# A change to a kernel

A Trainium2 kernel in Tile for eight cores. Each change is traced through the code before it is run; then its result is given, and at the end why.

## The inputs

From the reference program:

~~~python
D_MODEL = 1024
BATCH = 1
SEQ = 1024
DEPTH = 2
N_A = DEPTH // 2
N_B = DEPTH - N_A
MEM_LEN = 256
MEM_HEADS = 4
MEM_DH = D_MODEL // (2 * MEM_HEADS)
MEM_WIDTH = MEM_HEADS * MEM_DH
GLA_HEADS = 4
GLA_DV = D_MODEL // (2 * GLA_HEADS)
GLA_DK = GLA_DV // 2
GLA_QK = GLA_HEADS * GLA_DK
GLA_V = GLA_HEADS * GLA_DV
GLA_RANK = 16
GLA_TAU = 16.0
GLA_CHUNK = 64
NSA_HEADS = 8
NSA_GROUPS = 2
NSA_HPG = NSA_HEADS // NSA_GROUPS
NSA_DH = D_MODEL // (2 * NSA_HEADS)
NSA_WIDTH = NSA_HEADS * NSA_DH
KV_WIDTH = NSA_GROUPS * NSA_DH
CMP_BLOCK = 32
CMP_STRIDE = 16
CMP_HIDDEN = 256
SEL_BLOCK = 64
SEL_TOPN = 16
WINDOW = 512
Q_BLOCK = 128
FFN_DIM = ((8 * D_MODEL // 3 + 127) // 128) * 128
CONV_WIDTH = 3
EPS = 1e-6
A_PROJ = 2 * GLA_QK + 2 * GLA_V + GLA_RANK + MEM_WIDTH
B_PROJ = NSA_WIDTH + 3 * NSA_HEADS + MEM_WIDTH
SHARED_KV_PROJ = 6 * KV_WIDTH
kernel_name = 'yoco_gla_nsa_hybrid'
F32 = jnp.float32
~~~

The reference program's inputs, by name, type and shape, before any split over the cores:

~~~text
x: bfloat16 [1, 1024, 1024]
mem: bfloat16 [1, 256, 1024]
g_mix: bfloat16 [2, 1024]
g_ffn: bfloat16 [2, 1024]
g_mem: bfloat16 [2, 1024]
w_mem_kv: bfloat16 [2, 1024, 1024]
w_up: bfloat16 [2, 1024, 5632]
conv_w: bfloat16 [2, 3, 2816]
conv_b: bfloat16 [2, 2816]
w_down: bfloat16 [2, 2816, 1024]
a_w_in: bfloat16 [1, 1024, 2064]
a_w_alpha: bfloat16 [1, 16, 256]
a_b_alpha: bfloat16 [1, 256]
a_g_head: bfloat16 [1, 128]
a_w_out: bfloat16 [1, 1024, 1024]
g_kv: bfloat16 [1024]
w_kv: bfloat16 [1024, 768]
pe_k: bfloat16 [32, 64]
pe_v: bfloat16 [32, 64]
w_ck1: bfloat16 [2048, 256]
w_ck2: bfloat16 [256, 64]
w_cv1: bfloat16 [2048, 256]
w_cv2: bfloat16 [256, 64]
b_w_in: bfloat16 [1, 1024, 1048]
b_w_out: bfloat16 [1, 1024, 1024]
g_final: bfloat16 [1024]
~~~

## The kernel

This version passes the check below. Parts that the changes do not touch are left out, as marked.

~~~python
import math
import numpy as np
import ml_dtypes
import concourse.bass as bass
from concourse import mybir
# ... lines 6 to 11 stand in the diff
G8 = [list(range(8))]
NEG = -1e30
EPS = 1e-6
# ... lines 15 to 71 left out
def kernel(tc, ins, outs):
# ... lines 73 to 82 left out
    MT = [(0, 128), (128, 128), (256, 96)]
# ... lines 84 to 89 left out
    ):
        def psum(name, dt=F32, n=512):
            return pp.tile([128, n], dt, name=name, tag="ps")
        def big(name, shape, tag="u", bufs=6, dt=HF):
            return bp.tile(shape, dt, name=name, tag=tag, bufs=bufs)
        def load(dst, src, eng=None):
            return (eng or nc.sync).dma_start(out=dst, in_=src)
# ... lines 97 to 101 left out
        vecA = ctile("vecA", [36, 128])
        nc.gpsimd.memset(vecA[:], 0.0)
        grow = ctile("grow", [16, 128])
        load(grow[:], ins["g_mix"].rearrange("l (k p) -> (l k) p", p=128), nc.scalar)
        xt = [big(f"xt{H}", [128, 4, 1024], dt=BF) for H in range(2)]
        xr = ins["x"][0].rearrange("(h i p) d -> h p i d", h=2, p=128)
        for i2 in range(2):
            load(xt[0][:, 2 * i2:2 * i2 + 2, :], xr[0][:, 2 * i2:2 * i2 + 2, :])
        walpha = ctile("walpha", [16, 128])
        load(walpha[:, 0:64], ins["a_w_alpha"][0], nc.scalar)
# ... lines 112 to 117 stand in the diff
        load(wA[:, :, 256:320], awin[:, :, bass.ds(pid * 64 + 1024, 64)])
        load(wA[:, :, 0:64], awin[:, :, bass.ds(hh * 64, 64)])
        load(wA[:, :, 64:128], awin[:, :, bass.ds(hh * 64 + 256, 64)])
        small = ctile("small", [128, 16], F32)
        load(small[:], tab["small"][:])
# ... lines 123 to 129 stand in the diff
        wM = [big(f"wM{l}", [128, 8, 192], dt=BF) for l in range(2)]
        def load_wm(l):
            src = ins["w_mem_kv"][l].rearrange("(k p) c -> p k c", p=128)
# ... lines 133 to 139 left out
        load(vec[67:68, 0:64], ins["a_g_head"][:])
        wO = []
        for l, nm in ((0, "a_w_out"), (1, "b_w_out")):
# ... lines 143 to 153 left out
        for mt, (o, m) in enumerate(MT):
# ... lines 155 to 160 left out
        ones = ctile("ones", [128, 128])
# ... lines 162 to 165 left out
        halfc = cp.tile([128, 8], F32, name="halfc")
# ... lines 167 to 173 left out
        for H in range(2):
# ... lines 175 to 178 left out
        for H in range(2):
# ... lines 180 to 193 left out
        ps = psum("ps_g", BF, 1024)
# ... lines 195 to 198 left out
        def vecA_prep():
            ps = psum("ps_g2", BF, 1024)
            nc.tensor.transpose(ps[:, 0:36], vecA[:], ident[0:36, 0:36])
            nc.vector.tensor_copy(vecAf[:], ps[:, 0:36])
            nc.vector.tensor_scalar(vecAf[:, 33:34], vecAf[:, 32:33], -1.0, None, ALU.mult)
        def vec_prep():
            ps = psum("ps_g3", BF, 1024)
            nc.tensor.transpose(ps[:, 0:80], vec[:], ident[0:80, 0:80])
            nc.vector.tensor_copy(vecf[:], ps[:, 0:80])
            nc.vector.tensor_scalar(vecf[:, 70:76], vecf[:, 44:50], 0.5, None, ALU.mult)
        balf, nbalf, gheadf, gfin = vecAf[:, 32:33], vecAf[:, 33:34], vecf[0:64, 67:68], vecf[:, 68:69]
        def after(insts, ref):
            for t in insts:
                tc.add_manual_dep(t.ins, ref.ins.name, mybir.DependencyInfo(mybir.DependencyClass.Sync, mybir.DependencyReason.DATA))
        def load_ffn(l, ref=None):
# ... lines 214 to 217 left out
            wd = wp.tile([128, 3, 8, 128], BF, name=f"wd{l}", tag="wd")
            dsrc = ins["w_down"][l].rearrange("(r c) d -> c r d", r=8)
            for mt, (o, m) in enumerate(MT):
                ld.append(load(wd[0:m, mt, :, :], dsrc[o:o + m, :, :]))
            if ref is not None:
                after(ld, ref)
            return wu, wd
        def build_dg(l):
            dg = wp.tile([128, 3, 3, 128], BF, name=f"dg{l}", tag="dg")
            for mt, (o, m) in enumerate(MT):
                for j in range(3):
                    c = 26 + mt * 6 + l * 3 + j
# ... lines 230 to 238 stand in the diff
            nc.vector.tensor_tensor(hl[:, 1, :], s4[:], hl[:, 0, :], ALU.subtract)
            ps = psum("ps_sbc")
            for i in range(4):
                for e in range(2):
                    nc.tensor.matmul(ps[:, i * 128:(i + 1) * 128], lhsT=hl[:, e, i:i + 1].broadcast_to([128, 128]), rhs=ident[:], start=e == 0, stop=e == 1)
            sb = kp.tile([128, 512], F32, name="sbc", bufs=3)
            nc.scalar.copy(sb[:], ps[:])
            return sb
        memT = big("memT", [128, 8, 256])
        memn = big("memn", [128, 2, 1024])
# ... lines 249 to 255 stand in the diff
            for i in range(2):
                nc.vector.tensor_scalar(memn[:, i, :], memt[:, i, :], msc[:, i:i + 1], None, ALU.mult)
        def mem_prep():
            for i in range(2):
                ps = psum("ps_mt", HF, 1024)
                for k in range(8):
                    nc.tensor.transpose(ps[:, k * 128:(k + 1) * 128], memn[:, i, k * 128:(k + 1) * 128], identh[:])
                nc.scalar.copy(memT[:, :, i * 128:(i + 1) * 128], ps[:].rearrange("p (k t) -> p k t", k=8))
        def mem_kv(l):
            wg = wM[l][:].bitcast(HF)
            for k in range(8):
                nc.vector.tensor_scalar(wg[:, k, :], wM[l][:, k, :], vecAf[:, l * 8 + k:l * 8 + k + 1], None, ALU.mult)
            ps = psum("ps_mk")
            for k in range(8):
                nc.tensor.matmul(ps[:, 0:256], lhsT=wg[:, k, 0:128], rhs=memT[:, k, :], start=k == 0, stop=k == 7)
            mkT = cp.tile([128, 256], HF, name=f"mkT{l}")
            nc.vector.tensor_copy(mkT[:], ps[:, 0:256])
            mv = cp.tile([128, 2, 65], HF, name=f"mv{l}")
            nc.vector.memset(mv[:], 1.0)
            ps = psum("ps_mv")
            for i in range(2):
                for k in range(8):
                    nc.tensor.matmul(ps[:, i * 64:(i + 1) * 64], lhsT=memT[:, k, i * 128:(i + 1) * 128], rhs=wg[:, k, 128:192], start=k == 0, stop=k == 7)
            nc.vector.tensor_copy(mv[:, :, 0:64], ps[:, 0:128].rearrange("p (i c) -> p i c", i=2))
            return mkT, mv
        xg0, sbc0, s0 = [], [], []
# ... lines 282 to 288 stand in the diff
                    nc.vector.tensor_tensor_reduce(out=junk[:], in0=xt[H][:, i, :], in1=xt[H][:, i, :], op0=ALU.mult, op1=ALU.add, scale=1.0, scalar=0.0, accum_out=st[:, i:i + 1])
            s4 = cp.tile([128, 4], F32, name=f"s0_{H}")
            rsqrt(s4[:], st[:], 1.0 / 1024, 4)
            xg = big(f"xg0_{H}", [128, 8, 512], "xg", 3)
            for kk in range(4):
                ps = psum("ps_xT", BF, 1024)
# ... lines 295 to 298 left out
                for k2 in range(2):
                    k = kk * 2 + k2
                    if k2 == 0:
                        nc.vector.tensor_scalar(xg[:, k, :], ps[:, 0:512], gmixf[:, k:k + 1], None, ALU.mult)
                    else:
                        nc.scalar.activation(xg[:, k, :], ps[:, 512:1024], ACT.Copy, scale=gmixf[:, k:k + 1])
            s0.append(s4)
            xg0.append(xg)
        def x_prep2(H):
# ... lines 308 to 314 stand in the diff
                ps = psum("ps_ms")
                for i in range(2):
                    q = j * 2 + i
                    nc.tensor.matmul(ps[:, i * 256:(i + 1) * 256], lhsT=mqT[:, q * 128:(q + 1) * 128], rhs=mkT[:], start=True, stop=True)
                nc.vector.tensor_reduce(nm[:, 2 * j:2 * j + 2], ps[:].rearrange("p (i m) -> p i m", i=2), AX.X, ALU.max, negate=True)
            nmb = kp.tile([128, 4], BF, name="nmb_m")
            nc.vector.tensor_copy(nmb[:], nm[:])
            return nmb
        def mem_p2(mqT, mkT, nmb):
# ... lines 324 to 332 stand in the diff
                nc.tensor.matmul(ps[:], lhsT=ones[0:1, :], rhs=nmr[:], start=False, stop=True)
                nc.scalar.activation(pt[:, i, :], ps[:], ACT.Exp, scale=128 ** -0.5)
            return pt
        def mem_p3(pt, mv):
            ps = psum("ps_mo")
            pv = ps[:, 0:260].rearrange("p (q d) -> p q d", q=4)
            for q in range(4):
                for i in range(2):
                    nc.tensor.matmul(pv[:, q, :], lhsT=pt[:, i, q * 128:(q + 1) * 128], rhs=mv[:, i, :], start=i == 0, stop=i == 1)
            rc = kp.tile([128, 4, 1], F32, name="rc_m")
            nc.vector.reciprocal(rc[:], pv[:, :, 64:65])
            ob = kp.tile([128, 4, 64], HF, name="ob_m")
            nc.vector.tensor_tensor(ob[:], pv[:, :, 0:64], rc[:].broadcast_to([128, 4, 64]), ALU.mult)
            return ob
        def mem_t(ob, ps):
            for q in range(4):
                nc.tensor.matmul(ps[64:128, q * 128:(q + 1) * 128], lhsT=ob[:, q, :], rhs=identh[:], start=True, stop=True)
        def gather(dst, src, stream):
            with tc.collective(replica_groups=G8, shared_outs=[dst], sems=1, stream=stream) as cc:
                (recv,) = cc.sems
                inc = cc.remote_dma_broadcast_einops(dst, src, remote_sem=recv, repeat="R p f -> S p R f")
                cc.wait_inc(recv, inc, acquire=[dst])
        class Sent:
# ... lines 356 to 398 stand in the diff
        def gla(H):
            xg, s4 = xg0[H], s0[H]
# ... lines 401 to 429 stand in the diff
            Fk = kp.tile([64, 8, 1], F32, name="Fk")
            nc.scalar.activation(Fk[:], lm[:], ACT.Exp, scale=1.0 / 16)
            Mq = kp.tile([64, 8, 1], F32, name="Mq")
            nc.scalar.activation(Mq[:], b3[0:64, :, 31:32], ACT.Exp, scale=1.0 / 16)
# ... lines 434 to 443 stand in the diff
            nc.vector.tensor_tensor(qi[:].rearrange("p (c t) -> p c t", t=64), qt[:].rearrange("p (c t) -> p c t", t=64), Mq[:].broadcast_to([64, 8, 64]), ALU.mult)
            yield
            ps_v = psum("ps_v")
# ... lines 447 to 453 stand in the diff
            nc.vector.tensor_tensor(vt[:, :, 64:128], pv4[:, :, bass.ds(voth, 1), :].rearrange("p i o e -> p i (o e)"), sb4, ALU.mult)
# ... lines 455 to 468 stand in the diff
                nc.tensor.transpose(ps_kt[:, i * 64:(i + 1) * 64], kh[:, i * 128:(i + 1) * 128], ident[0:64, 0:64])
            kht = kp.tile([128, 4, 64], BF, name="kht")
            nc.scalar.copy(kht[:], ps_kt[:, 0:256].rearrange("p (i d) -> p i d", i=4))
            ps_a = psum("ps_a")
            for i in range(4):
                nc.tensor.matmul(ps_a[:, i * 128:(i + 1) * 128], lhsT=kt[:, i * 128:(i + 1) * 128], rhs=qt[:, i * 128:(i + 1) * 128], start=True, stop=True)
            nc.vector.copy_predicated(attb[H][:], gmask[:], ps_a[:])
            kvs = [psum(f"ps_kv{j}") for j in range(2)]
            for i in range(4):
                for j in range(2):
                    nc.tensor.matmul(kvs[j][0:64, i * 128:(i + 1) * 128], lhsT=kht[64 * j:64 * j + 64, i, :], rhs=vt[64 * j:64 * j + 64, i, :], start=True, stop=True)
            Sb = kp.tile([64, 8, 128], HF, name="Sb", bufs=1)
            if H == 1:
                nc.scalar.copy(Sb[:, 0, :], Sst[:, 8, :])
            for c in range(8):
                src = 8 if (H == 1 and c == 0) else c
                i, j = c // 2, c % 2
                nc.vector.scalar_tensor_tensor(Sst[:, c + 1, :], Sst[:, src, :], Dc[:, c, :], kvs[j][0:64, i * 128:(i + 1) * 128], ALU.mult, ALU.add)
            if H == 0:
                nc.scalar.copy(Sb[:, 0:4, :], Sst[:, 0:4, :])
            else:
# ... lines 490 to 495 stand in the diff
                nc.tensor.matmul(ps_o[:, i * 128:(i + 1) * 128], lhsT=vt[:, i, :], rhs=attb[H][:, i * 128:(i + 1) * 128], start=True, stop=False)
# ... lines 497 to 516 stand in the diff
            gather(omg[:], om[:], f"o{H}")
            omgs[0, H] = omg
        xcur = []
        def x_own():
            for H in range(2):
                ps = psum("ps_xo", BF, 1024)
                for i in range(4):
                    nc.tensor.transpose(ps[:, i * 128:(i + 1) * 128], xo[:, H * 4 + i, :], ident[:])
# ... lines 525 to 541 stand in the diff
        refs = {}
        ugs = {}
        def ffn_up(l, H, h, W):
            wu, wd, dg = W
            def evac_a(mt):
                o, m = MT[mt]
                a = kp.tile([128, 514], HF, name="a_s")
                if H == 0:
# ... lines 550 to 564 stand in the diff
                o, m = MT[mt]
                a, bs = a_s[mt], b_s[mt]
# ... lines 567 to 573 stand in the diff
                u = u2[H] if mt == 2 else kp.tile([128, 512], HF, name="u_s", bufs=3)
                refs["u", l, H, mt] = nc.vector.scalar_tensor_tensor(u[0:m, :], psc[0:m, :], vecf[0:m, 44 + cc:45 + cc], bs[0:m, :], ALU.add, ALU.mult)
                g = big(f"ug{l}{H}{mt}", [128, 8, 512])
                gather(g[:], u[:], f"u{H}{mt}")
                ugs[l, H, mt] = g
            pa, pb, a_s, b_s = {}, {}, {}, {}
            for mt, (o, m) in enumerate(MT):
                pa[mt] = psum("ps_ua")
                proj(pa[mt], wu, o, m, h.xg)
# ... lines 583 to 585 left out
                yield
                pb[mt] = psum("ps_ub")
                proj(pb[mt], wu, 352 + o, m, h.xg)
                if mt == 0:
                    scales(h)
                    evac_a(0)
                evac_b(mt)
# ... lines 593 to 602 stand in the diff
            wkv = ins["w_kv"].rearrange("(k p) c -> p k c", p=128)
            masks = ctile("masks", [128, 4, 128], BF, "t3")
            load(masks[:], tab["masks"][:])
            cmask = ctile("cmask", [128, 8, 64], BF, "t4")
            load(cmask[:], tab["cmask"][:])
            cmaskT = ctile("cmaskT", [64, 1024], BF, "t1")
# ... lines 609 to 613 left out
            wc1 = cp.tile([128, 32, 64], BF, name="wc1", tag="t2")
            load(wc1[0:64], ins["w_ck1"].rearrange("(j d) c -> d j c", d=64))
            load(wc1[64:128], ins["w_cv1"].rearrange("(j d) c -> d j c", d=64))
            wc2 = cp.tile([128, 4, 64], BF, name="wc2")
            load(wc2[0:64], ins["w_ck2"].rearrange("(r p) d -> p r d", p=64))
            load(wc2[64:128], ins["w_cv2"].rearrange("(r p) d -> p r d", p=64))
            pe = kp.tile([32, 128], BF, name="pe", bufs=1)
            load(pe[:, 0:64], ins["pe_k"][:])
            load(pe[:, 64:128], ins["pe_v"][:])
            for pos, idx in ((0, 2), (64, 4), (128, 0), (192, 1), (256, 3), (320, 5)):
                load(wB[:, :, pos:pos + 64], wkv[:, :, bass.ds(grp * 64 + idx * 128, 64)])
            bwin = ins["b_w_in"][0].rearrange("(k p) c -> p k c", p=128)
            load(wB[:, :, 384:387], bwin[:, :, bass.ds(pid * 3 + 512, 3)])
            load(wB[:, :, 392:456], bwin[:, :, bass.ds(pid * 64, 64)])
# ... lines 628 to 645 stand in the diff
                ps = psum("ps_peb")
                for j in range(32):
                    nc.tensor.matmul(ps[r0:r0 + 64, 0:1], lhsT=wc1[r0:r0 + 64, j, :], rhs=peT[r0:r0 + 64, j:j + 1], start=j == 0, stop=j == 31)
                nc.vector.tensor_copy(pebias[r0:r0 + 64, :], ps[r0:r0 + 64, 0:1])
            L1["pebias"] = pebias
            L1["kcvc"] = cp.tile([128, 1024], HF, name="kcvc", tag="t0")
        def nsa(H, h):
            wB, wc1, wc2, masks, cmask, cmaskT, pebias = (L1[k] for k in ("wBh", "wc1", "wc2", "masks", "cmask", "cmaskT", "pebias"))
            kcvc = L1["kcvc"]
            xg = h.xg
            cs = slice(H * 512, H * 512 + 512)
            om = kp.tile([128, 512], HF, name="om")
# ... lines 658 to 662 left out
            sbc, s4 = h.sbc, h.s4
# ... lines 664 to 671 left out
            n0, nn = (0, 31) if H == 0 else (31, 32)
# ... lines 673 to 682 left out
            g1 = kp.tile([128, 32], F32, name="g1")
# ... lines 684 to 690 left out
            gather(hg[:], hs[:], f"h{H}")
            gl = kp.tile([128, 4, 3], F32, name="gl")
            for i2 in range(2):
                ps = psum("ps_vv")
                pv = ps[:, 0:264].rearrange("p (i c) -> p i c", i=2)
                for i in range(2):
                    tt = i2 * 2 + i
                    for k in range(8):
                        nc.tensor.matmul(pv[:, i, 0:131], lhsT=xg[:, k, tt * 128:(tt + 1) * 128], rhs=wB[:, k, 256:387], start=k == 0, stop=k == 7)
                kt0 = H * 4 + i2 * 2
                sc = s4[:, i2 * 2:i2 * 2 + 2].unsqueeze(2)
                for br in range(2):
                    nc.vector.tensor_tensor(Vp[:, kt0:kt0 + 2, br, 0:64], pv[:, :, br * 64:br * 64 + 64], sc.broadcast_to([128, 2, 64]), ALU.mult)
# ... lines 704 to 714 stand in the diff
            for qq in range(4):
                qi = H * 4 + qq
                ql = qp[0:68, qi * 128:(qi + 1) * 128]
                for seg in range(qi // 4 + 1):
                    k0, k1 = seg * 4, min(qi + 1, seg * 4 + 4)
                    n = (k1 - k0) * 128
                    ps = psum("ps_s1")
                    diag = k1 == qi + 1
# ... lines 723 to 725 left out
                    nc.vector.tensor_reduce(mx[:, 0, qq, seg:seg + 1], ps[:, 0:n], AX.X, ALU.max)
                lo = max(0, qi - 4)
                segs = [(lo, qi + 1)] if qi < 4 else [(lo, qi), (qi, qi + 1)]
                for si, (k0, k1) in enumerate(segs):
                    n = (k1 - k0) * 128
                    ps = psum("ps_w1")
                    diag = k1 == qi + 1
                    low = qi >= 4 and k0 == lo
                    nc.tensor.matmul(ps[:, 0:n], lhsT=ql, rhs=kp_w[0:68, k0 * 128:k1 * 128], start=True, stop=not (diag or low))
                    if diag:
                        nc.tensor.matmul(ps[:, n - 128:n], lhsT=ident[:], rhs=masks[:, 0, :], start=False, stop=True)
                    if low:
# ... lines 738 to 743 stand in the diff
            ps = psum("ps_kc2")
            for r in range(4):
                nc.tensor.matmul(ps[0:64, 0:32], lhsT=wc2[0:64, r, :], rhs=hsel[0:64, r, :], start=r == 0, stop=r == 3)
            nc.vector.tensor_copy(kp_c[0:64, c0:c0 + 32], ps[0:64, 0:32])
# ... lines 748 to 750 left out
            nc.vector.tensor_copy(vcp[c0:c0 + 32, 0:64], ps[0:32, 0:64])
            nk = 32 * (H + 1)
            ps = psum("ps_c1")
            for qq in range(4):
                qi = H * 4 + qq
                nc.tensor.matmul(ps[:, qq * nk:(qq + 1) * nk], lhsT=qp[0:68, qi * 128:(qi + 1) * 128], rhs=kp_c[0:68, 0:nk], start=True, stop=False)
                nc.tensor.matmul(ps[:, qq * nk:(qq + 1) * nk], lhsT=ident[:], rhs=cmask[:, qi, 0:nk], start=False, stop=True)
            nc.vector.tensor_reduce(mx[:, 2, :, 0], ps[:, 0:4 * nk].rearrange("p (q n) -> p q n", q=4), AX.X, ALU.max)
            nm = kp.tile([128, 4, 3], F32, name="nm")
            nc.vector.tensor_reduce(nm[:].rearrange("p q b -> p b q"), mx[:], AX.X, ALU.max, negate=True)
            nc.vector.tensor_tensor(nm[:, :, 2], nm[:, :, 2], small[:, 2 + H * 4:6 + H * 4], ALU.mult)
            nmb = kp.tile([128, 4, 3], BF, name="nmb")
            nc.vector.tensor_copy(nmb[:], nm[:])
            pt_m = mem_p2(mqT, mk[1][0], nmb_m)
            ps = psum("ps_nm")
            for qq in range(4):
                nc.tensor.matmul(ps[0:3, qq * 128:(qq + 1) * 128], lhsT=nmb[:, qq, :], rhs=ident[:], start=True, stop=True)
            nc.scalar.copy(qp[96:99, cs], ps[0:3, :])
            ob_m = mem_p3(pt_m, mk[1][1])
# ... lines 770 to 776 stand in the diff
                ps = psum("ps_s2")
                diag = kt >= 4 * H
                nc.tensor.matmul(ps[:, 0:n], lhsT=kp_s[0:99, kt * 128:(kt + 1) * 128], rhs=qp[0:99, q0 * 128:q0 * 128 + n], start=True, stop=not diag)
                if diag:
                    nc.tensor.matmul(ps[:, 0:128], lhsT=ident[:], rhs=masks[:, 1, :], start=False, stop=True)
                nc.scalar.activation(pts[:, kt, 512 - n:512], ps[:, 0:n], ACT.Exp)
                q1 = min(kt + 5, 4 * H + 4)
                n = (q1 - q0) * 128
                low = kt + 4 < 4 * H + 4
                ps = psum("ps_w2")
                nc.tensor.matmul(ps[:, 0:n], lhsT=kp_w[0:99, kt * 128:(kt + 1) * 128], rhs=qp[0:99, q0 * 128:q0 * 128 + n], start=True, stop=not (diag or low))
# ... lines 788 to 801 left out
            for q2 in range(2):
                ps = psum("ps_pv")
                pv = ps[:, 0:390].rearrange("p (q b d) -> p q b d", q=2, b=3)
                for q1_ in range(2):
                    qq = q2 * 2 + q1_
                    qi = H * 4 + qq
# ... lines 808 to 813 left out
                    nc.tensor.matmul(pv[:, q1_, 0, :], lhsT=ptc[0:nk, qc], rhs=vcp[0:nk, :], start=True, stop=True)
# ... lines 815 to 818 left out
                ob = kp.tile([128, 2, 3, 64], HF, name="ob")
                nc.vector.tensor_tensor(ob[:], pv[:, :, :, 0:64], wg[:].unsqueeze(3).broadcast_to([128, 2, 3, 64]), ALU.mult)
                for q1_ in range(2):
                    qq = q2 * 2 + q1_
                    for b in range(3):
                        nc.tensor.matmul(pst[0:64, qq * 128:(qq + 1) * 128], lhsT=ob[:, q1_, b, :], rhs=identh[:], start=b == 0, stop=b == 2)
            nc.vector.tensor_copy(om[:], pst[:])
# ... lines 826 to 874 stand in the diff
        run(g1)
# ... lines 876 to 920 stand in the diff
        run(n1, 2)
        run(up0, 2)
        f1 = out_proj(1, 1)
        run(up0)
        send_stat(f1)
# ... lines 926 to 933 stand in the diff
~~~

## The check

Each version is built for the chip and then run in the instruction-level simulator with its race detector on. The run must end, and the outputs must be finite and agree with the reference within bounds. A version can fail by a data race, a semaphore race, a deadlock, NaN or inf, wrong values, a read of memory that it has not written, or a refusal by the build. The simulator fills memory that was never written with NaN and refuses most reads of bytes that still belong to an earlier tile. Tile gives a tile its slot at its first write; tiles of one tag take their slots in the order in which the code first writes them, while other ready work may be reordered; a deadlock over slots is found when the kernel is built.

## Change 1, to the kernel above

~~~diff
--- before.py
+++ after.py
@@ -6,6 +6,8 @@
 BF = mybir.dt.bfloat16
 HF = mybir.dt.float16
 F32 = mybir.dt.float32
+I32 = mybir.dt.int32
+U16 = mybir.dt.uint16
 ACT = mybir.ActivationFunctionType
 ALU = mybir.AluOpType
 AX = mybir.AxisListType
@@ -112,6 +114,7 @@
         load(walpha[:, 64:128], ins["a_w_alpha"][0], nc.scalar)
         load(vecA[32:33, 0:64], ins["a_b_alpha"][:], nc.scalar)
         load(vecA[32:33, 64:128], ins["a_b_alpha"][:], nc.scalar)
+        load(vecA[0:16, :], ins["g_mem"].rearrange("l (k p) -> (l k) p", p=128), nc.scalar)
         wA = wp.tile([128, 8, 464], BF, name="wA")
         awin = ins["a_w_in"][0].rearrange("(k p) c -> p k c", p=128)
         load(wA[:, :, 320:336], awin[:, :, 1536:1552])
@@ -123,7 +126,6 @@
         load(wA[:, :, 128:256], awin[:, :, bass.ds(hh * 128 + 512, 128)])
         for i2 in range(2):
             load(xt[1][:, 2 * i2:2 * i2 + 2, :], xr[1][:, 2 * i2:2 * i2 + 2, :])
-        load(vecA[0:16, :], ins["g_mem"].rearrange("l (k p) -> (l k) p", p=128))
         memt = big("memt", [128, 2, 1024], dt=BF)
         load(memt[:], ins["mem"][0].rearrange("(i p) d -> p i d", p=128))
         load(wA[:, :, 336:464], awin[:, :, bass.ds(hh * 128 + 1552, 128)])
@@ -230,9 +232,16 @@
                     nc.vector.tensor_scalar(dg[0:m, mt, j, 0:m], ident[0:m, 0:m], vecf[0:m, c:c + 1], None, ALU.mult)
             return dg
         def rsqrt(dst, ms, scale, n):
-            tmp = kp.tile([128, 8], F32, name="rst")
-            nc.vector.tensor_scalar(tmp[:, 0:n], ms, scale, EPS, ALU.mult, ALU.add)
-            nc.gpsimd.tensor_tensor(dst, tmp[:, 0:n], halfc[:, 0:n], ALU.pow)
+            r = kp.tile([128, 4, 8], F32, name="rst")
+            v, hv, y, t = (r[:, i, 0:n] for i in range(4))
+            nc.vector.tensor_scalar(v, ms, scale, EPS, ALU.mult, ALU.add)
+            nc.vector.tensor_scalar(hv, v, -0.5, None, ALU.mult)
+            nc.vector.tensor_scalar(t.bitcast(I32), v.bitcast(I32), 1, None, ALU.logical_shift_right)
+            nc.vector.tensor_scalar(y.bitcast(I32), t.bitcast(I32), -1.0, 1597463007.0, ALU.mult, ALU.add)
+            for it in range(3):
+                nc.vector.tensor_tensor(t, y, y, ALU.mult)
+                nc.vector.tensor_tensor(t, t, hv, ALU.mult)
+                nc.vector.scalar_tensor_tensor(dst if it == 2 else y, t, 1.5, y, ALU.add, ALU.mult)
         def sbc_from(s4):
             hl = kp.tile([128, 2, 4], BF, name="s_hl")
             nc.vector.tensor_copy(hl[:, 0, :], s4[:])
@@ -249,7 +258,7 @@
         def mem_stat():
             mss = kp.tile([128, 2], F32, name="mss")
             for i in range(2):
-                junk = kp.tile([128, 1024], BF, name="junk", tag="f", bufs=9)
+                junk = kp.tile([128, 1024], BF, name="junk", tag="f", bufs=8)
                 nc.scalar.activation(junk[:], memt[:, i, :], ACT.Square, accum_out=mss[:, i:i + 1])
             msc = cp.tile([128, 2], F32, name="msc")
             rsqrt(msc[:], mss[:], 1.0 / 1024, 2)
@@ -282,7 +291,7 @@
         def x_prep(H):
             st = kp.tile([128, 4], F32, name="st0")
             for i in range(4):
-                junk = kp.tile([128, 1024], BF, name="junk2", tag="f", bufs=9)
+                junk = kp.tile([128, 1024], BF, name="junk2", tag="f", bufs=8)
                 if i % 2 == 0:
                     nc.scalar.activation(junk[:], xt[H][:, i, :], ACT.Square, accum_out=st[:, i:i + 1])
                 else:
@@ -308,7 +317,7 @@
             sbc0.append(sbc_from(s0[H]))
         def proj(ps, W, c0, m, xg):
             for k in range(8):
-                nc.tensor.matmul(ps[0:m, :], lhsT=W[:, k, c0:c0 + m], rhs=xg[:, k, :], start=k == 0, stop=k == 7)
+                nc.tensor.matmul(ps[0:m, :], lhsT=W[:, k, c0:c0 + m], rhs=xg[:, k, 0:512], start=k == 0, stop=k == 7)
         def mem_p1(mqT, mkT):
             nm = kp.tile([128, 4], F32, name="nm_m")
             for j in range(2):
@@ -324,9 +333,9 @@
             psr = psum("ps_mr")
             for q in range(4):
                 nc.tensor.matmul(psr[0:1, q * 128:(q + 1) * 128], lhsT=nmb[:, q:q + 1], rhs=ident[:], start=True, stop=True)
-            nmr = kp.tile([1, 512], BF, name="nmr_m", tag="h", bufs=20)
+            nmr = kp.tile([1, 512], BF, name="nmr_m", tag="h", bufs=19)
             nc.scalar.copy(nmr[:], psr[0:1, :])
-            pt = kp.tile([128, 2, 512], HF, name="pt_m", tag="f", bufs=9)
+            pt = kp.tile([128, 2, 512], HF, name="pt_m", tag="f", bufs=8)
             for i in range(2):
                 ps = psum("ps_mst")
                 nc.tensor.matmul(ps[:], lhsT=mkT[:, i * 128:(i + 1) * 128], rhs=mqT[:], start=True, stop=False)
@@ -356,43 +365,38 @@
             pass
         def send_x(ps, gcol, nm, H):
             h = Sent()
-            h.H = H
-            xb = kp.tile([128, 512], HF, name="xb", tag="h", bufs=20)
-            if gcol is None:
-                nc.vector.tensor_tensor(xb[:], ps[:], xcur[H][:], ALU.add)
-            else:
-                nc.vector.scalar_tensor_tensor(xb[:], ps[:], gcol, xsc[H][:], ALU.mult, ALU.add)
-            h.xb = xb
-            if nm is not None:
-                h.xg = big(f"xg_{nm}{H}", [128, 8, 512], "xg", 3)
-                gather(h.xg[:], xb[:], f"x{H}")
             t = kp.tile([128, 512], F32, name=f"xc_{nm}{H}", tag="xc", bufs=4)
             nc.vector.tensor_tensor(t[:], ps[:], xcur[H][:], ALU.add)
             xcur[H] = t
-            h.sq = kp.tile([128, 512], BF, name="sq", tag="h", bufs=20)
+            h.sq = kp.tile([128, 512], BF, name="sq", tag="h", bufs=19)
             nc.scalar.activation(h.sq[:], t[:], ACT.Square)
+            h.xw = kp.tile([128, 520], U16, name="xb", bufs=3)
+            h.xb = h.xw[:].bitcast(HF)
+            if gcol is None:
+                nc.vector.tensor_copy(h.xb[:, 0:512], t[:])
+            else:
+                nc.vector.tensor_scalar(h.xb[:, 0:512], t[:], gcol, None, ALU.mult)
+            h.H, h.nm = H, nm
             return h
-        def prescale(H, gcol):
-            t = kp.tile([128, 512], F32, name=f"xs{H}", tag="f", bufs=9)
-            nc.vector.tensor_scalar(t[:], xcur[H][:], gcol, None, ALU.mult)
-            xsc[H] = t
-        xsc = {}
+        def put_stat(h, dst, n):
+            ps = psum("ps_st")
+            for i in range(n // 128):
+                nc.tensor.matmul(ps[:, i:i + 1], lhsT=h.sq[:, i * 128:(i + 1) * 128], rhs=ones[:, 0:1], start=True, stop=True)
+            nc.vector.tensor_copy(dst.bitcast(F32), ps[:, 0:n // 128])
         def send_stat(h):
-            ps = psum("ps_st")
-            for i in range(4):
-                nc.tensor.matmul(ps[:, i:i + 1], lhsT=h.sq[:, i * 128:(i + 1) * 128], rhs=ones[:, 0:1], start=True, stop=True)
-            st = kp.tile([128, 4], F32, name="stx")
-            nc.vector.tensor_copy(st[:], ps[:, 0:4])
-            h.sg = kp.tile([128, 8, 4], F32, name="stg")
-            gather(h.sg[:], st[:], f"s{h.H}")
-        def recv_stat(sg):
+            put_stat(h, h.xw[:, 512:520], 512)
+            h.xr = big(f"xg_{h.nm}{h.H}", [128, 8, 520], "xg", 3, U16)
+            h.xg = h.xr[:].bitcast(HF)
+            gather(h.xr[:], h.xw[:], f"x{h.H}")
+        def recv_stat(fg, n):
+            k = n // 128
             ms = kp.tile([128, 4], F32, name="msx")
-            nc.vector.tensor_reduce(ms[:], sg[:].rearrange("p r i -> p i r"), AX.X, ALU.add)
+            nc.vector.tensor_reduce(ms[:, 0:k], fg[:, :, n:n + 2 * k].bitcast(F32).rearrange("p r i -> p i r"), AX.X, ALU.add)
             s4 = kp.tile([128, 4], F32, name="s4x", bufs=4)
-            rsqrt(s4[:], ms[:], 1.0 / 1024, 4)
+            rsqrt(s4[:, 0:k], ms[:, 0:k], 1.0 / 1024, k)
             return s4
         def scales(h):
-            h.s4 = recv_stat(h.sg)
+            h.s4 = recv_stat(h.xr, 512)
             h.sbc = sbc_from(h.s4)
         omgs = {}
         mk = {}
@@ -401,29 +405,32 @@
             om = kp.tile([128, 512], HF, name="om")
             ps_r = psum("ps_r")
             proj(ps_r, wA, 256, 80, xg)
-            x_prep2(H)
-            sbc = sbc0[H]
-            alr = kp.tile([16, 512], HF, name="alr", tag="h", bufs=20)
-            nc.vector.tensor_tensor(alr[:], ps_r[64:80, :], sbc[64:80, :], ALU.mult)
-            rT = kp.tile([64, 512], HF, name="rT", tag="h", bufs=20)
-            nc.vector.tensor_tensor(rT[:], ps_r[0:64, :], sbc[0:64, :], ALU.mult)
             ps_qk = psum("ps_qk")
             proj(ps_qk, wA, 0, 128, xg)
+            x_prep2(H)
+            if H == 0:
+                vecA_prep()
+            sbc = sbc0[H]
+            alr = kp.tile([16, 512], HF, name="alr", tag="h", bufs=19)
+            nc.vector.tensor_tensor(alr[:], ps_r[64:80, :], sbc[64:80, :], ALU.mult)
+            rT = kp.tile([64, 512], HF, name="rT", tag="h", bufs=19)
+            nc.vector.tensor_tensor(rT[:], ps_r[0:64, :], sbc[0:64, :], ALU.mult)
+            yield
             ps_z = psum("ps_z")
             nc.tensor.matmul(ps_z[:], lhsT=walpha[:], rhs=alr[:], start=True, stop=True)
-            ab = kp.tile([128, 512], F32, name="ab", tag="f", bufs=9)
+            ab = kp.tile([128, 512], F32, name="ab", tag="f", bufs=8)
             nc.scalar.activation(ab[:], ps_z[:], ACT.Abs, bias=balf)
             nc.scalar.activation(ab[:], ab[:], ACT.Exp, scale=-1.0)
             nc.scalar.activation(ab[:], ab[:], ACT.Ln, bias=bln[:, 0:1])
-            mn = kp.tile([128, 512], F32, name="mn", tag="f", bufs=9)
+            mn = kp.tile([128, 512], F32, name="mn", tag="f", bufs=8)
             nc.scalar.activation(mn[:], ps_z[:], ACT.Relu, scale=-1.0, bias=nbalf)
             nc.vector.tensor_tensor(mn[:], mn[:], ab[:], ALU.add)
-            b = kp.tile([128, 512], F32, name="bcs", tag="f", bufs=9)
+            b = kp.tile([128, 512], F32, name="bcs", tag="f", bufs=8)
             nc.vector.tensor_tensor_scan(b[:], scanm[:], mn[:], 0.0, ALU.mult, ALU.subtract)
             b3 = b[:].rearrange("p (c t) -> p c t", t=64)
-            bm = kp.tile([128, 512], F32, name="bm", tag="f", bufs=9)
+            bm = kp.tile([128, 512], F32, name="bm", tag="f", bufs=8)
             nc.vector.tensor_tensor(bm[:].rearrange("p (c t) -> p c t", t=64), b3, b3[:, :, 31:32].broadcast_to([128, 8, 64]), ALU.subtract)
-            E = kp.tile([128, 512], F32, name="E", tag="f", bufs=9)
+            E = kp.tile([128, 512], F32, name="E", tag="f", bufs=8)
             nc.scalar.activation(E[:], bm[:], ACT.Exp, scale=small[:, 0:1], bias=small[:, 1:2])
             lm = kp.tile([64, 8, 1], F32, name="lm")
             nc.vector.tensor_tensor(lm[:], b3[0:64, :, 63:64], b3[0:64, :, 31:32], ALU.subtract)
@@ -434,10 +441,10 @@
             Dc = kp.tile([64, 8, 1], F32, name="Dc")
             nc.scalar.activation(Dc[:], b3[0:64, :, 63:64], ACT.Exp, scale=1.0 / 16)
             nc.vector.tensor_tensor(E[:], E[:], sbc[:], ALU.mult)
-            qt = kp.tile([64, 512], BF, name="qt", tag="h", bufs=20)
-            kt = kp.tile([64, 512], BF, name="kt", tag="h", bufs=20)
-            kh = kp.tile([64, 512], BF, name="kh", tag="h", bufs=20)
-            qi = kp.tile([64, 512], BF, name="qi", tag="h", bufs=20)
+            qt = kp.tile([64, 512], BF, name="qt", tag="h", bufs=19)
+            kt = kp.tile([64, 512], BF, name="kt", tag="h", bufs=19)
+            kh = kp.tile([64, 512], BF, name="kh", tag="h", bufs=19)
+            qi = kp.tile([64, 512], BF, name="qi", tag="h", bufs=19)
             nc.vector.tensor_tensor(kt[:], ps_qk[64:128, :], E[64:128, :], ALU.mult)
             nc.vector.tensor_tensor(kh[:].rearrange("p (c t) -> p c t", t=64), kt[:].rearrange("p (c t) -> p c t", t=64), Fk[:].broadcast_to([64, 8, 64]), ALU.mult)
             nc.vector.tensor_tensor(qt[:], ps_qk[0:64, :], E[0:64, :], ALU.mult)
@@ -447,7 +454,7 @@
             for i in range(4):
                 for k in range(8):
                     nc.tensor.matmul(ps_v[:, i * 128:(i + 1) * 128], lhsT=xg[:, k, i * 128:(i + 1) * 128], rhs=wA[:, k, 128:256], start=k == 0, stop=k == 7)
-            vt = kp.tile([128, 4, 128], HF, name="vt", tag="h", bufs=20)
+            vt = kp.tile([128, 4, 128], HF, name="vt", tag="h", bufs=19)
             pv4 = ps_v[:].rearrange("p (i s e) -> p i s e", i=4, s=2)
             sb4 = s4[:].unsqueeze(2).broadcast_to([128, 4, 64])
             nc.vector.tensor_tensor(vt[:, :, 0:64], pv4[:, :, bass.ds(vown, 1), :].rearrange("p i o e -> p i (o e)"), sb4, ALU.mult)
@@ -455,14 +462,12 @@
             yield
             ps_q = psum("ps_mq")
             proj(ps_q, wA, 336, 128, xg)
-            mqT = kp.tile([128, 512], HF, name="mqT", tag="h", bufs=20)
+            mqT = kp.tile([128, 512], HF, name="mqT", tag="h", bufs=19)
             nc.vector.tensor_tensor(mqT[:], ps_q[:], sbc[:], ALU.mult)
-            sg = kp.tile([64, 512], F32, name="sgr", tag="f", bufs=9)
+            sg = kp.tile([64, 512], F32, name="sgr", tag="f", bufs=8)
             nc.vector.tensor_scalar(sg[:], rT[:], -80.0, None, ALU.max)
             nc.scalar.activation(sg[:], sg[:], ACT.Exp, scale=-1.0)
             nc.scalar.activation(sg[:], sg[:], ACT.Ln, bias=bln[0:64, 0:1])
-            yield
-            nmb = mem_p1(mqT, mk[0][0])
             yield
             ps_kt = psum("ps_kt", BF, 1024)
             for i in range(4):
@@ -490,6 +495,8 @@
                 nc.scalar.copy(Sb[:, 1:4, :], Sst[:, 1:4, :])
             nc.scalar.copy(Sb[:, 4:8, :], Sst[:, 4:8, :])
             yield
+            nmb = mem_p1(mqT, mk[0][0])
+            yield
             pt = mem_p2(mqT, mk[0][0], nmb)
             ps_o = psum("ps_o")
             for i in range(4):
@@ -497,20 +504,20 @@
                 for j in range(2):
                     c = 2 * i + j
                     nc.tensor.matmul(ps_o[:, c * 64:(c + 1) * 64], lhsT=Sb[:, c, :], rhs=qi[:, c * 64:(c + 1) * 64], start=False, stop=j == 1)
-            osq = kp.tile([128, 512], BF, name="osq", tag="h", bufs=20)
+            osq = kp.tile([128, 512], BF, name="osq", tag="h", bufs=19)
             nc.scalar.activation(osq[:], ps_o[:], ACT.Square)
             yield
             ob = mem_p3(pt, mk[0][1])
             ps_n = psum("ps_n")
             nc.tensor.matmul(ps_n[0:64, :], lhsT=ones[:, 0:64], rhs=osq[:], start=True, stop=True)
-            rs = kp.tile([64, 512], F32, name="rs", tag="f", bufs=9)
+            rs = kp.tile([64, 512], F32, name="rs", tag="f", bufs=8)
             nc.scalar.activation(rs[:], ps_n[0:64, :], ACT.Ln, scale=1.0 / 128, bias=bln[0:64, 1:2])
             nc.vector.scalar_tensor_tensor(rs[:], rs[:], 0.5, sg[:], ALU.mult, ALU.add)
             nc.scalar.activation(rs[:], rs[:], ACT.Exp, scale=-1.0)
             ps_m = psum("ps_mT")
             mem_t(ob, ps_m)
             nc.scalar.copy(om[64:128, :], ps_m[64:128, :])
-            og = kp.tile([64, 512], F32, name="og", tag="f", bufs=9)
+            og = kp.tile([64, 512], F32, name="og", tag="f", bufs=8)
             nc.vector.scalar_tensor_tensor(og[:], ps_o[0:64, :], gheadf, rT[:], ALU.mult, ALU.mult)
             nc.vector.tensor_tensor(om[0:64, :], og[:], rs[:], ALU.mult)
             omg = big(f"omg0_{H}", [128, 8, 512], "u", 6)
@@ -525,17 +532,16 @@
                 t = kp.tile([128, 512], F32, name=f"xc{H}", tag="xc", bufs=4)
                 nc.scalar.copy(t[:], ps[:, 0:512])
                 xcur.append(t)
-        def add_proj(terms, nm, mid=None):
+        def add_proj(terms, nm, mid=None, nc_=512):
             ps = psum("ps_" + nm)
             n = len(terms)
             for i, (w, r) in enumerate(terms):
                 if mid is not None and i == n // 2:
                     mid()
-                nc.tensor.matmul(ps[:], lhsT=w, rhs=r, start=i == 0, stop=i == n - 1)
+                nc.tensor.matmul(ps[:, 0:nc_], lhsT=w, rhs=r, start=i == 0, stop=i == n - 1)
             return ps
         def out_proj(l, H):
             g = vecf[:, 24 + l:25 + l]
-            prescale(H, g)
             ps = add_proj([(wO[l][:, k, :], omgs[l, H][:, k, :]) for k in range(8)], f"op{l}")
             return send_x(ps, g, f"f{l}", H)
         halo = {}
@@ -550,15 +556,16 @@
                     nc.vector.memset(a[:, 0:2], 0.0)
                 else:
                     nc.vector.tensor_copy(a[0:m, 0:2], halo[l, mt][0:m, :])
-                nc.vector.tensor_tensor(a[0:m, 2:514], pa[mt][0:m, :], h.sbc[0:m, :], ALU.mult)
+                ev = nc.vector.tensor_tensor(a[0:m, 2:514], pa[mt][0:m, :], h.sbc[0:m, :], ALU.mult)
                 if H == 0:
                     hl = kp.tile([128, 2], HF, name=f"halo{mt}", tag=f"halo{mt}")
                     nc.vector.tensor_copy(hl[0:m, :], a[0:m, 512:514])
                     halo[l, mt] = hl
                 a_s[mt] = a
+                refs["a", l, H, mt] = ev
             def evac_b(mt):
                 o, m = MT[mt]
-                bs = kp.tile([128, 512], HF, name="b_s", tag="h", bufs=20)
+                bs = kp.tile([128, 512], HF, name="b_s", tag="h", bufs=19)
                 nc.vector.scalar_tensor_tensor(bs[0:m, :], pb[mt][0:m, :], 0.5, h.sbc[0:m, :], ALU.mult, ALU.mult)
                 b_s[mt] = bs
             def conv(mt):
@@ -567,7 +574,7 @@
                 psc = psum("ps_uc")
                 for j in range(3):
                     nc.tensor.matmul(psc[0:m, :], lhsT=dg[0:m, mt, j, 0:m], rhs=a[0:m, j:j + 512], start=j == 0, stop=j == 2)
-                th = kp.tile([128, 512], HF, name="th", tag="h", bufs=20)
+                th = kp.tile([128, 512], HF, name="th", tag="h", bufs=19)
                 cc = mt * 2 + l
                 nc.scalar.activation(th[0:m, :], psc[0:m, :], ACT.Tanh, scale=0.5, bias=vecf[0:m, 70 + cc:71 + cc])
                 nc.vector.scalar_tensor_tensor(bs[0:m, :], th[0:m, :], 1.0, bs[0:m, :], ALU.add, ALU.mult)
@@ -593,10 +600,10 @@
                 if mt == 2:
                     conv(2)
                 yield
-        def down(l, H, W, mid=None):
+        def down(l, H, W, mid=None, c0=0, n=512):
             wd = W[1]
-            terms = [(wd[0:m, mt, r, :], ugs[l, H, mt][0:m, r, :]) for mt, (o, m) in enumerate(MT) for r in range(8)]
-            return add_proj(terms, f"dn{l}", mid)
+            terms = [(wd[0:m, mt, r, :], ugs[l, H, mt][0:m, r, c0:c0 + n]) for mt, (o, m) in enumerate(MT) for r in range(8)]
+            return add_proj(terms, f"dn{l}", mid, n)
         L1 = {}
         def l1_loads():
             wB = wp.tile([128, 8, 584], BF, name="wB")
@@ -628,18 +635,19 @@
             load(wB[:, :, 456:584], bwin[:, :, bass.ds(hh * 128 + 536, 128)])
             load_wo(1, "b_w_out")
             L1.update(wB=wB, masks=masks, cmask=cmask, cmaskT=cmaskT, wc1=wc1, wc2=wc2, pe=pe)
-        def l1_prep():
-            wB, wc1 = L1["wB"], L1["wc1"]
-            wBh = wB[:].bitcast(HF)
-            for k in range(8):
+        def fold(k, ref):
+            wB = L1["wB"]
+            L1["wBh"] = wBh = wB[:].bitcast(HF)
+            with tc.issue_after(ref.ins):
                 nc.vector.tensor_scalar(wBh[:, k, 0:384], wB[:, k, 0:384], vecf[:, 16 + k:17 + k], None, ALU.mult)
                 nc.vector.tensor_scalar(wBh[:, k, 384:387], wB[:, k, 384:387], gmixf[:, 8 + k:9 + k], None, ALU.mult)
                 nc.vector.tensor_scalar(wBh[:, k, 392:584], wB[:, k, 392:584], gmixf[:, 8 + k:9 + k], None, ALU.mult)
-            L1["wBh"] = wBh
+        def l1_prep():
+            wc1 = L1["wc1"]
             ps = psum("ps_pe", BF, 1024)
             nc.tensor.transpose(ps[:, 0:32], L1["pe"][:], ident[0:32, 0:32])
             peT = cp.tile([128, 32], BF, name="peT")
-            nc.vector.tensor_copy(peT[:], ps[:, 0:32])
+            nc.scalar.copy(peT[:], ps[:, 0:32])
             pebias = cp.tile([128, 1], F32, name="pebias")
             for b in range(2):
                 r0 = 64 * b
@@ -704,11 +712,11 @@
                 nc.vector.tensor_tensor(gl[:, i2 * 2:i2 * 2 + 2, :], pv[:, :, 128:131], sc.broadcast_to([128, 2, 3]), ALU.mult)
             nc.scalar.activation(gl[:], gl[:], ACT.Tanh, scale=0.5)
             nc.vector.tensor_scalar(gl[:], gl[:], 1.0, 0.5, ALU.add, ALU.mult)
+            yield
             ps = psum("ps_mq1")
             proj(ps, wB, 456, 128, xg)
-            mqT = kp.tile([128, 512], HF, name="mqT", tag="h", bufs=20)
+            mqT = kp.tile([128, 512], HF, name="mqT", tag="h", bufs=19)
             nc.vector.tensor_tensor(mqT[:], ps[:], sbc[:], ALU.mult)
-            nmb_m = mem_p1(mqT, mk[1][0])
             yield
             mx = kp.tile([128, 3, 4, 2], F32, name="mx")
             nc.vector.memset(mx[:], -3.0e38)
@@ -738,6 +746,8 @@
                         nc.tensor.matmul(ps[:, 0:128], lhsT=ident[:], rhs=masks[:, 2, :], start=False, stop=True)
                     nc.vector.tensor_reduce(mx[:, 1, qq, si:si + 1], ps[:, 0:n], AX.X, ALU.max)
                 yield
+            nmb_m = mem_p1(mqT, mk[1][0])
+            yield
             c0 = 32 * H
             hsel = kp.tile([128, 4, 32], HF, name="hsel")
             nc.vector.tensor_scalar(hsel[:], hg[:, bass.ds(vgrp * 4, 4), :], 0.5, None, ALU.mult)
@@ -770,7 +780,7 @@
             yield
             pts = big(f"pts{H}", [128, 8, 512])
             ptw = big(f"ptw{H}", [128, 8, 512])
-            ptc = kp.tile([64, 512], HF, name="ptc", tag="h", bufs=20)
+            ptc = kp.tile([64, 512], HF, name="ptc", tag="h", bufs=19)
             for kt in range(4 * H + 4):
                 q0 = max(kt, 4 * H)
                 n = (4 * H + 4 - q0) * 128
@@ -826,49 +836,60 @@
             omg = big(f"omg1_{H}", [128, 8, 512], "u", 6)
             gather(omg[:], om[:], f"o{H}")
             omgs[1, H] = omg
-        def final1(H, ps):
-            h = send_x(ps, gfin, None, H)
+        class Fin:
+            pass
+        def fin_mm(H, c0, n, mid=None):
+            h = Fin()
+            h.H, h.c0, h.n = H, c0, n
+            ps = down(1, H, W1, mid, c0, n)
+            t = kp.tile([128, 512], F32, name="xfin", tag="f", bufs=8)
+            nc.vector.tensor_tensor(t[:, 0:n], ps[:, 0:n], xcur[H][:, c0:c0 + n], ALU.add)
+            h.xb = kp.tile([128, 512], HF, name="xbf", tag="h", bufs=19)
+            nc.vector.tensor_scalar(h.xb[:, 0:n], t[:, 0:n], gfin, None, ALU.mult)
+            h.sq = kp.tile([128, 512], BF, name="sqf", tag="h", bufs=19)
+            nc.scalar.activation(h.sq[:, 0:n], t[:, 0:n], ACT.Square)
             return h
-        def final2(h):
-            H = h.H
+        def fin_out(h):
+            H, c0, n = h.H, h.c0, h.n
+            k = n // 128
+            ob = kp.tile([128, 520], U16, name="xb", bufs=3)
             ps = psum("ps_fin", HF, 1024)
-            for i in range(4):
+            for i in range(k):
                 nc.tensor.transpose(ps[:, i * 128:(i + 1) * 128], h.xb[:, i * 128:(i + 1) * 128], identh[:])
-            ob = kp.tile([128, 512], HF, name="ofin", tag="h", bufs=20)
-            nc.vector.tensor_copy(ob[:], ps[:, 0:512])
-            fg = big(f"fg{H}", [128, 8, 512], "u", 6)
-            gather(fg[:], ob[:], f"x{H}")
-            send_stat(h)
-            s4 = recv_stat(h.sg)
-            fo = big(f"fo{H}", [128, 4, 1024], "xg", 3, BF)
-            dst = out[0, H * 512:(H + 1) * 512, :].rearrange("(i p) d -> p i d", p=128)
-            for i in range(4):
+            nc.vector.tensor_copy(ob[:, 0:n].bitcast(HF), ps[:, 0:n])
+            put_stat(h, ob[:, n:n + 2 * k], n)
+            fg = big(f"fg{H}{c0}", [128, 8, n + 2 * k], "u", 6, U16)
+            fgh = fg[:].bitcast(HF)
+            gather(fg[:], ob[:, 0:n + 2 * k], f"fin{H}{c0}")
+            s4 = recv_stat(fg, n)
+            fo = big(f"fo{H}{c0}", [128, k, 1024], "xg", 3, BF)
+            dst = out[0, H * 512 + c0:H * 512 + c0 + n, :].rearrange("(i p) d -> p i d", p=128)
+            for i in range(k):
                 o_ = fo[:, i, :].rearrange("p (r f) -> p r f", r=8)
-                i_ = fg[:, :, i * 128:(i + 1) * 128]
-                if i % 2 == 0:
-                    nc.vector.tensor_scalar(o_, i_, s4[:, i:i + 1], None, ALU.mult)
-                else:
-                    nc.scalar.activation(o_, i_, ACT.Copy, scale=s4[:, i:i + 1])
-                nc.sync.dma_start(out=dst[:, i], in_=fo[:, i, :])
+                nc.vector.tensor_scalar(o_, fgh[:, :, i * 128:(i + 1) * 128], s4[:, i:i + 1], None, ALU.mult)
+                (nc.sync if i % 2 == 0 else nc.scalar).dma_start(out=dst[:, i], in_=fo[:, i, :])
         def run(g, n=1):
             for _ in range(n):
                 next(g, None)
         x_prep(0)
-        vecA_prep()
         g0 = gla(0)
-        run(g0)
+        run(g0, 2)
         x_prep(1)
         run(g0, 2)
         mem_stat()
         g1 = gla(1)
+        run(g1, 2)
+        mem_prep()
+        run(g0)
+        mk[0] = mem_kv(0)
+        run(g0)
+        vec_prep()
+        run(g0)
         run(g1)
-        mem_prep()
-        mk[0] = mem_kv(0)
-        run(g0, 2)
-        vec_prep()
-        run(g0, 2)
-        run(g1, 3)
+        run(g0)
+        run(g1)
         x_own()
+        run(g1)
         f0 = out_proj(0, 0)
         W0 = load_ffn(0)
         l1_loads()
@@ -876,45 +897,55 @@
         send_stat(f0)
         run(g1)
         W0 = W0 + (build_dg(0),)
+        mk[1] = mem_kv(1)
         run(g1)
-        mk[1] = mem_kv(1)
         up0 = ffn_up(0, 0, f0, W0)
         run(up0, 2)
+        fold(0, refs["a", 0, 0, 0])
         f1 = out_proj(0, 1)
         run(up0)
         send_stat(f1)
-        run(up0, 3)
+        fold(1, refs["a", 0, 0, 1])
+        run(up0)
+        fold(2, refs["a", 0, 0, 1])
+        l1_prep()
+        run(up0)
+        fold(3, refs["a", 0, 0, 2])
+        run(up0)
+        fold(4, refs["a", 0, 0, 2])
         up1 = ffn_up(0, 1, f1, W0)
         run(up1, 2)
-        with tc.issue_after(refs["u", 0, 0, 2].ins):
-            l1_prep()
-        run(up1, 2)
+        fold(5, refs["a", 0, 1, 0])
+        fold(6, refs["a", 0, 1, 0])
+        run(up1)
+        fold(7, refs["a", 0, 1, 1])
         h0 = send_x(down(0, 0, W0), None, "l1", 0)
         run(up1)
         send_stat(h0)
-        run(up1)
+        run(up1, 2)
         n0 = nsa(0, h0)
         run(n0, 2)
         h1 = send_x(down(0, 1, W0), None, "l1", 1)
         W1 = load_ffn(1, refs["kc", 0])
+        run(n0)
+        send_stat(h1)
         with tc.issue_after(refs["kc", 0].ins):
             W1 = W1 + (build_dg(1),)
-        run(n0)
-        send_stat(h1)
-        run(n0, 3)
-        run(n0)
+        run(n0, 4)
+        run(n0, 2)
         n1 = nsa(1, h1)
         run(n1)
-        run(n0, 4)
+        run(n0, 2)
+        run(n1)
+        run(n0, 3)
         run(n1)
         run(n1)
-        run(n0, 2)
-        run(n1, 3)
+        run(n0)
+        run(n1, 4)
+        f0 = out_proj(1, 0)
         run(n1)
-        f0 = out_proj(1, 0)
-        run(n1, 2)
         send_stat(f0)
-        run(n1, 2)
+        run(n1, 4)
         up0 = ffn_up(1, 0, f0, W1)
         run(n1, 4)
         run(up0)
@@ -926,8 +957,7 @@
         run(up0, 2)
         up1 = ffn_up(1, 1, f1, W1)
         run(up1, 6)
-        prescale(0, gfin)
-        prescale(1, gfin)
-        e0 = final1(0, down(1, 0, W1))
-        e1 = final1(1, down(1, 1, W1, lambda: final2(e0)))
-        final2(e1)
+        e0 = fin_mm(0, 0, 512)
+        e1 = fin_mm(1, 0, 256, lambda: fin_out(e0))
+        e2 = fin_mm(1, 256, 256, lambda: fin_out(e1))
+        fin_out(e2)
~~~

### Trace

1. The diff in order.
 - New names I32 and U16.
 - The g_mem load into vecA[0:16] moves earlier, to the scalar queue.
 - rsqrt becomes a VectorE bit trick plus three Newton trips, in tile "rst" [128,4,8].
 - Tag "f" goes from 9 to 8 slots, tag "h" from 20 to 19.
 - proj reads xg[:, k, 0:512].
 - send_x fills an "xb" tile [128,520] U16 with three slots. put_stat and send_stat put the sums in columns 512:520 and make one gather into xr [128,8,520], tag "xg".
 - gla: ps_qk and vecA_prep come earlier, a yield is added, and mem_p1 moves after Sb.
 - evac_a records refs["a"]; fold splits the wB scaling by k.
 - nsa: a yield before ps_mq1, and mem_p1 moves after the score loop.
 - The final phase becomes fin_mm/fin_out over 512, 256 and 256 columns, with streams fin00, fin10 and fin1256.
 - The driver is reordered.

2. vecA. The gpsimd memset of vecA comes first in the code, then the loads of rows 32 and 0:16; all are tracked writes. vecA_prep transposes afterwards. vecAf is read through balf in gla's second segment, and vecA_prep sits in the first segment of g0, before its yield. mem_kv(0) comes later still. Closed.

3. rsqrt. With v = 1.0 the bits are 0x3f800000, and the shift gives 532676608. `t * -1.0 + 1597463007.0` gives about 1064786399. The Trainium skill states that VectorE's ALU is fp32 and integers are exact only below 2^24, so is the guess ruined? At 1e9 the fp32 spacing is 64, so the error is some 64 units in the last place of the guess, about 1e-5 relative, far below the guess's own few percent. Each trip forms t = y·y·(−0.5v), then (t + 1.5)·y, which is Newton's step. Trips 0 and 1 write y; trip 2 writes dst. Three trips end near fp32 accuracy. v is at least EPS, so the sign bit is clear. Does the shift see raw bits? Both of its views are I32 and a shift runs in raw-bit mode. Every slice of r is written before it is read.

4. The packed payload. In send_x, columns 0:512 of xw are written through the HF view by tensor_copy or tensor_scalar; gcol times t equals the old ps·gcol + xcur·gcol. put_stat writes `dst.bitcast(F32)` with dst = xw[:, 512:520]: 8 U16 become 4 F32, from byte 1024, a multiple of 4. All 520 columns are written before the gather, so no NaN travels. For n = 256, k = 2: the sums stand in ob[:, 256:260], byte 512, and the gather sends ob[:, 0:260], matching fg [128,8,260]. A received row is 520 bytes, so each rank's sums start at 520r + 512, a multiple of 4. The F32 view is [128,8,2], reduced over r to [128,2]; rsqrt gets k = 2 columns. For the wide case the view is [128,8,4]. Readers of xg stop at 512: proj by its new slice, ps_vv by tt·128. The printed lines leave no stat column read as fp16.

5. PSUM in put_stat. Four matmuls with start=True write columns 0 to 3 of one bank. The Trainium skill says first_mm clears bits over the bank, not data, and each column is one complete group, so earlier columns stay. In fin_out, run as `mid`, the outer accumulation has its own tile and thus its own bank. Closed.

6. gla segments now: (1) r, qk, sbc; (2) z to qi; (3) v; (4) mq, sg; (5) kt to Sb; (6) mem_p1; (7) pt, o; (8) rest. The driver gives g0 2, 2, 1, 1, 1, 1 = 8. Segment 6 follows mk[0], and segment 8, which reads gheadf, follows vec_prep. g1 gets 2, 1, 1, 1, then the unchanged run before send_stat(f0), then 1 and 1, again 8. f1's out_proj comes after that, so omgs[0,1] exists. out_proj(0,0) follows x_own and g0's last segment. Sst: g0's segment 5 precedes g1's. Closed by count.

7. Slots of "h" and "f". With g0 through segment 4 live are rT, qt, kt, kh, qi, vt, mqT, seven; g1's first two segments add six, making 13 of 19. For "f": g0's sg plus g1's ab, mn, b, bm, E make 6 of 8; later sg, pt_m, rs, og with the other sg make 5. prescale's held "f" tiles are gone, and xb has left "h". Some nsa tiles are in left-out lines.

8. "xg", three slots, in write order: xg0_0, xg0_1, f00, f01, l10, l11, f10, f11, then three fo. f01 takes xg0_0's slot, whose readers (g0) are traced earlier. l11 needs f00's, freed with up0 of layer 0. f10 needs f01's, freed with up1. f11 needs l10's; n0 is complete before out_proj(1,0). "xb": at most two are held between send_x and send_stat, of three; the final ob tiles follow their release. "u" at the end: six ug tiles; down(1,0) frees three before fg00 is written, and those serve all three fg tiles. No cycle.

9. fold. refs["a",0,0,0] comes from evac_a(0) in up0's second step. The calls for mt 1 and 2 lie in left-out lines, but fold uses them only after the pa[1] and pa[2] steps, where evacuation belongs. k runs 0 to 7 once each, all before nsa(0), whose wBh key is set by the first fold. In-place bf16 to fp16 keeps each element's address. The ref and the folds are all VectorE, so issue_after adds edges on the right engine. l1_prep no longer needs wBh; peT is copied by ScalarE, which may read PSUM.

10. nsa gets two yields more. n0's runs were 2, 1, 3, 1, 4, 2 = 13 and are now 2, 1, 4, 2, 2, 3, 1 = 15. n1's were 17, with the later run(n1, 2), and are 19. Both gain two, so n0 ends before out_proj(1,0). refs["kc",0] is still read after run(n0, 2). mqT and nmb_m are local, and nmb_m is set before mem_p2. The issue_after around build_dg(1) uses the same ref; dg0's readers (up1) are earlier.

11. Space: xb adds 3·1040 = 3120 bytes before padding, xg 3·128 = 384; "h" gives back 1024 and "f" 2048; stx and stg vanish while rst grows by 96 a slot. Growth is small and the total cannot be formed from the printed lines.

12. Final phase. fin_mm takes ug[..., c0:c0+n] with c0 = 0 or 256, and xcur with the same columns. fin_out writes out rows from H·512 + c0: 0–511, 512–767, 768–1023, no gap or overlap. s4 columns 0:k only are read. Separate stream names keep three gathers apart.

13. Weighing: no fault followed to an end. The riskiest new access is the F32 view of the received U16 rows; it is closed by put_stat's write ahead of the one gather and by the 4-byte multiples. Residual doubt lies in the builder's acceptance of the integer operations and in slot pressure in left-out lines. The forecast is a pass.

Verdict before the run: it passes the check (chance of passing: 81 in 100).

### Result

The version passed the check.

## Why change 1 passed

A near version produced NaN or inf:

~~~text
concourse.bass_interp.WorkerFailure: Worker process crashed during simulation: 1 (exit code 1), 2 (exit code 1), 3 (exit code 1), 4 (exit code 1), 5 (exit code 1), 6 (exit code 1), 7 (exit code 1), 8 (exit code 1)
Worker 1 raised bass_rust.NonfiniteError: xb_848 has 13 nan elements, 0.01953125%
(The other workers' errors are in this exception's `raised`, and on stderr.)
~~~

From that version to this one (the hunks that bear on the fault; 2 others are left out):

~~~diff
--- before.py
+++ after.py
@@ -8,4 +8,5 @@
 F32 = mybir.dt.float32
 I32 = mybir.dt.int32
+U16 = mybir.dt.uint16
 ACT = mybir.ActivationFunctionType
 ALU = mybir.AluOpType
@@ -370,5 +371,6 @@
             h.sq = kp.tile([128, 512], BF, name="sq", tag="h", bufs=19)
             nc.scalar.activation(h.sq[:], t[:], ACT.Square)
-            h.xb = kp.tile([128, 520], HF, name="xb", bufs=3)
+            h.xw = kp.tile([128, 520], U16, name="xb", bufs=3)
+            h.xb = h.xw[:].bitcast(HF)
             if gcol is None:
                 nc.vector.tensor_copy(h.xb[:, 0:512], t[:])
@@ -383,7 +385,8 @@
             nc.vector.tensor_copy(dst.bitcast(F32), ps[:, 0:n // 128])
         def send_stat(h):
-            put_stat(h, h.xb[:, 512:520], 512)
-            h.xg = big(f"xg_{h.nm}{h.H}", [128, 8, 520], "xg", 3)
-            gather(h.xg[:], h.xb[:], f"x{h.H}")
+            put_stat(h, h.xw[:, 512:520], 512)
+            h.xr = big(f"xg_{h.nm}{h.H}", [128, 8, 520], "xg", 3, U16)
+            h.xg = h.xr[:].bitcast(HF)
+            gather(h.xr[:], h.xw[:], f"x{h.H}")
         def recv_stat(fg, n):
             k = n // 128
@@ -850,11 +853,12 @@
             H, c0, n = h.H, h.c0, h.n
             k = n // 128
-            ob = kp.tile([128, 520], HF, name="xb", bufs=3)
+            ob = kp.tile([128, 520], U16, name="xb", bufs=3)
             ps = psum("ps_fin", HF, 1024)
             for i in range(k):
                 nc.tensor.transpose(ps[:, i * 128:(i + 1) * 128], h.xb[:, i * 128:(i + 1) * 128], identh[:])
-            nc.vector.tensor_copy(ob[:, 0:n], ps[:, 0:n])
+            nc.vector.tensor_copy(ob[:, 0:n].bitcast(HF), ps[:, 0:n])
             put_stat(h, ob[:, n:n + 2 * k], n)
-            fg = big(f"fg{H}{c0}", [128, 8, n + 2 * k], "u", 6)
+            fg = big(f"fg{H}{c0}", [128, 8, n + 2 * k], "u", 6, U16)
+            fgh = fg[:].bitcast(HF)
             gather(fg[:], ob[:, 0:n + 2 * k], f"fin{H}{c0}")
             s4 = recv_stat(fg, n)
~~~

The place most easily broken is the payload that mixes fp16 data with the bits of F32 sums. put_stat writes four F32 sums through `dst.bitcast(F32)` into the last eight 2-byte columns. The low half of such a word is arbitrary mantissa bits, and in fp16 all-ones exponent bits with a nonzero mantissa are a NaN.

The near version declared that tile `[128, 520], HF`. Its message reports 13 nan elements, 0.01953125%, which gives 66560 = 128·520 elements, so it concerns a whole `xb` tile. Of these, 1024 are stat halves and 512 are low halves; about 1 in 32 random low halves has an all-ones exponent, some 16, which fits 13. The message names no instruction; likely it is the gather's read of all 520 columns.

The passing version closes this with `h.xw = kp.tile([128, 520], U16, name="xb", bufs=3)` and `gather(h.xr[:], h.xw[:], f"x{h.H}")`: checked as integers, the bytes cannot be NaN. The printed readers of the fp16 views stop short of the sums, and `fg[:, :, n:n + 2 * k].bitcast(F32)` restores the sums. fin_out does likewise.

The message shows that the fp16 tile was checked for nonfinite elements; the type of the view that is read decides, here the declared one, since the gather reads `h.xw[:]` without a bitcast, and the pass of the U16 version agrees with this. A copy would keep the bits on a chip; not run.

The trace in hindsight. The forecast was right. Step 4 came nearest: it followed the sums through the F32 view and found that no printed reader takes a stat column as fp16. Its words "All 520 columns are written before the gather, so no NaN travels" are false as an inference: the near version wrote all 520 columns too and still showed 13 NaN elements. What matters is the type under which the gather moves them, U16, which step 4 did not credit; step 13 repeats the gap.

The counts in steps 6 and 10 (8 and 8, 15 and 19) recount correctly. The slot reasoning in steps 7 and 8 rested partly on left-out lines. Step 1 is wrong that vecA_prep comes earlier: it stood before `g0 = gla(0)` and now follows the r and qk projections inside gla, which is later; step 2 places it rightly. Step 11 leaves out tag "u": fg for 512 columns now takes 8·520·2 = 8320 bytes, where the largest printed tile of that tag took 8192, so its six slots grow by 768 bytes. The pass settles for build and simulator the doubts about integer operations and slot pressure.

To carry over. When F32 bits are packed into the spare columns of an fp16 tile, check under which type each whole-tile operand, such as a gather, reads them: the simulator tests float-typed elements for NaN, and the low half of an F32 word can be one in fp16.
